# A change to a kernel

A Trainium2 kernel in raw Bass. Each change is traced through the code before it is run; then its result is given, and at the end why.

## The inputs

From the reference program:

~~~python
D_MODEL = 1024
BATCH = 1
SEQ = 256
DEPTH = 1
CHUNK = 64
Q_BLOCK = 128
D_A = D_MODEL // 2
N_A = 64
H_A = D_A // N_A
LORA_W = max(32, int(round(1.8 * D_A ** 0.5 / 32)) * 32)
LORA_A = max(32, int(round(1.8 * D_A ** 0.5 / 32)) * 32)
LORA_G = max(32, int(round(0.6 * D_A ** 0.8 / 32)) * 32)
LNX_EPS = 64e-5
D_B = D_MODEL // 2
HD_B = 64
H_B = D_B // HD_B
D_FF = ((8 * D_MODEL // 3 + 255) // 256) * 256
RMS_EPS = 1e-6
SHIFT_COLS = 3 * D_A + LORA_W + LORA_A + LORA_G
FOX_COLS = 3 * D_B + H_B
IN_COLS = SHIFT_COLS + FOX_COLS + 2 * D_MODEL
GRID_W = 64
CTX_LEN = 256
RET_HEADS = 4
RET_DK = 256
RET_DV = 512
RET_CHUNK = 128
FOURIER_GROUPS = 4
FOURIER_DG = 256
D_FF_2 = 2816
ROPE_BASE = 10000.0
EPS = 1e-6
N_MOD = 9
RET_QK = RET_HEADS * RET_DK
RET_V = RET_HEADS * RET_DV
FOURIER_W = FOURIER_GROUPS * FOURIER_DG
IN_COLS_2 = 2 * RET_QK + 2 * RET_V + FOURIER_W + 2 * D_MODEL
_drawn_inputs = setup_inputs
def setup_inputs(seed=0):
    out = dict(first_inputs(seed))
    for name, value in second_inputs(seed + 1).items():
        if name != "x":
            out[name + "_2"] = value
    return out
def setup_inputs(seed=0):
    import zlib
    import numpy as np
    out = dict(_drawn_inputs(seed))
    spreads = {}
    factors = {'rwkv_w_up': 8.0,
     'rwkv_a0': 5.093,
     'rwkv_k_k': 4.852,
     'rwkv_k_a': 3.773,
     'rwkv_lnx_g': 4.125,
     'rwkv_lnx_b': 8.0,
     'fox_q_norm': 7.586,
     'fox_k_norm': 8.0,
     'ffn2_norm': 2.987,
     'c_ctx_2': 3.62,
     'b_ada_2': 3.15,
     'norm_ffn1_2': 8.0,
     'norm_mix_2': 8.0,
     'ret_gn_w_2': 25.451,
     'norm_ffn2_2': 30.2,
     'norm_final_2': 8.094}
    for name, (base, spread) in spreads.items():
        noise = np.random.default_rng([zlib.crc32(name.encode()), seed]).standard_normal(out[name].shape)
        drawn = base * np.exp(spread * noise) if base else spread * noise
        out[name] = __import__('jax').numpy.asarray(drawn.astype(out[name].dtype))
    for name, factor in factors.items():
        out[name] = (out[name] * factor).astype(out[name].dtype)
    return out
~~~

## The kernel

This version passes the check below. Parts that the changes do not touch are left out, as marked.

~~~python
from contextlib import ExitStack
import numpy as np
import concourse.bass as bass
from concourse import mybir
F32 = mybir.dt.float32
F32R = mybir.dt.float32r
ALU = mybir.AluOpType
ACT = mybir.ActivationFunctionType
AX_X = mybir.AxisListType.X
P = 128
ROWS = 256
DM = 1024
KT = DM // P
# ... lines 14 to 19 left out
NC = ROWS // CH
RH, RDV = 4, 512
# ... lines 22 to 26 left out
PHASE = {}
def _phase(name, marks):
    PHASE[name] = len(MARKS)
# ... lines 30 to 43 left out
_phase("four_in", [1, 2] * 2)
# ... lines 45 to 58 left out
EVEN, ODD = ROWS // 2 + 2, ROWS // 2
BOTH = EVEN + ODD
# ... lines 61 to 93 left out
NORM = {n: k for k, n in enumerate(("na", "nb", "nf", "nc", "nd", "ng", "nh", "ni", "nj"))}
NORM_H = {n: k for k, n in enumerate(("na", "nb", "nc", "nf", "ne", "ng", "nh", "ni"))}
NORM_ACC = {n: k for k, n in enumerate(("na", "nb", "nf", "nc", "ng", "nh", "ni", "nj"))}
# ... lines 97 to 99 left out
for _name, _w in [("n1", 8), ("nm", 8), ("mu", 14), ("w0", 4), ("a0", 4), ("kk", 4), ("ka", 4), ("rk", 4),
                  ("lnxg", 4), ("lnxb", 4), ("fb", 1), ("qn", 1), ("kn", 1), ("n2", 8), ("nf", 8),
# ... lines 102 to 113 left out
def build(nc, stream, xin, params, consts, lora, bada, rope, dft, edge, iota, out):
    with ExitStack() as ctx:
        sems = {}
        def S(name):
            if name not in sems:
                sems[name] = ctx.enter_context(nc.semaphore(name))
            return sems[name]
# ... lines 121 to 142 left out
        NT = sb("NT", [P, KT, ROWS], D0 + 8192)
        NT2 = sb("NT2", [P, KT, ROWS], A0 + 49152)
# ... lines 145 to 162 left out
        LB = sb("LB", [P, RH, 4], off)
# ... lines 164 to 199 left out
        AR = sb("AR", [P, IT, NC, 2, CH], B2)
        BK = sb("BK", [P, IT, NC, 2, CH], C0)
        AV = sb("AV", [P, IT, NC, 2, CH], D0)
# ... lines 203 to 208 left out
        TTNK = sb("TTNK", [P, NC, 2, IT, CH], A0)
        TTR = sb("TTR", [P, NC, 2, IT, CH], A0 + 8192)
        X2 = sb("X2", [P, NC, 2, IT, CH], A0 + 16384)
        ZM = sb("ZM", [P, NC, IT, CH], A0 + 24576)
        BKR = sb("BKR", [P, NC, 2, IT, CH], A0 + 40960)
        AVR = sb("AVR", [P, NC, 2, IT, CH], A0 + 49152)
        WM = sb("WM", [P, NC, IT, CH], A0 + 57344)
# ... lines 216 to 218 left out
        GT = sb("GT", [P, NC - 1, IT, CH], A0 + 24576)
        ST = sb("ST", [P, NC, IT, CH], A0 + 36864)
# ... lines 221 to 235 left out
        RV = sb("RV", [P, 4, RH * RDV], A0 + 16384)
# ... lines 237 to 253 left out
        FX = [[sb(f"FX{q}{r}", [P, 512], o) for r, o in enumerate(oo)]
              for q, oo in enumerate(((A0 + 57408, A0 + 59456), (A0 + 61504, CON0 + CCOLS["lmask"][0] * 4)))]
        DFT = sb("DFT", [P, 2, BOTH + 8], B1)
        ZZ = sb("ZZ", [P, 8, BOTH], A0 + 49152)
        XS = sb("XS", [P, 2, 4, BOTH], A0, F32R)
# ... lines 259 to 266 left out
        M2_HI = sb("M2_HI", [P, KT, ROWS], A0, F32R)
        M2_LO = sb("M2_LO", [P, KT, ROWS], A0 + 8192, F32R)
        SG2 = sb("SG2", [P, 4, ROWS], A0 + 49152)
        MT2 = sb("MT2", [P, 2, 3, ROWS], A0 + 53248)
        PS = ctx.enter_context(nc.psum_tensor("PS", [P, 8, 512], F32))
        BK8 = [PS[:, i] for i in range(8)]
        ADAP = BK8[7]
        def gate_at(t):
            if t < 8:
                return G1[:, t]
            return G2[:, 2 * (t - 8) + 1] if t < 12 else G2[:, 2 * (t - 12)]
        def gate_psum(t):
            if t < 2:
# ... lines 280 to 290 stand in the diff
        NORM_BANK = dict(na=4, nb=3, nf=5, nc=2, nd=3, ng=3, nh=2, ni=2, nj=3)
        def sums(name):
            return BK8[NORM_BANK[name]][:, ROWS:ROWS + (4 if name == "nd" else 2)]
        def spread_of(name):
            return BK8[5][:, 0:512] if name == "nd" else BK8[NORM_BANK[name]][:, 0:ROWS]
        psum_ready = S("psum_ready")
        landed = [S(f"landed{i}") for i in range(RING)]
        hi_done, lo_done = S("hi_done"), S("lo_done")
        ada_used = S("ada_used")
        def raw(s):
            return RAW_OF[("w", s)]
        def split_hi(act, s, j=None, j0=0):
            if s >= NW:
                return
            u = raw(s)
            if s in FOLD:
                act.wait_ge(S("fold"), FOLD[s] + 1)
                act.wait_ge(psum_ready, MARK0[s - RING + 1])
                nc.scalar.activation(W_HI[s % RING][:], WSUM[:, FOLD[s] % 2], ACT.Copy).then_inc(hi_done, 1)
                return
            if j is None:
                act.wait_ge(landed[PLACE[u]], 16 * TURN[u])
                if s >= RING:
                    act.wait_ge(psum_ready, MARK0[s - RING + 1])
            else:
                act.wait_ge(landed[PLACE[u]], (j - j0) * 16 + 16 * TURN[u])
                act.wait_ge(psum_ready, (j - j0) * 12 + MARK0[s - RING + 1])
            nc.scalar.activation(W_HI[s % RING][:], RAW[PLACE[u]][:], ACT.Copy).then_inc(hi_done, 1)
# ... lines 319 to 330 left out
        def two(acc, w_hi, w_lo, x_hi, first, last=False):
# ... lines 332 to 338 left out
        def _(sp):
# ... lines 340 to 343 left out
            def free_raw(u, j=None, j0=0):
# ... lines 345 to 349 left out
                elif kind == "w":
# ... lines 351 to 376 left out
        def _(pool):
# ... lines 378 to 383 left out
            pool.dma_start(XC[:, 1], xin[1]).then_inc(S("ctx_in"), 16)
# ... lines 385 to 393 left out
            pool.wait_ge(S("d_arg"), RH)
            pool.dma_start(DFT[:], dft).then_inc(S("dft_in"), 16)
            pool.wait_ge(S("rscores"), RH)
# ... lines 397 to 399 left out
        def _(pe):
# ... lines 401 to 414 left out
            def norm(name, tmp=NT):
                for k in range(KT):
                    norm_sum(name, k, tmp)
# ... lines 418 to 441 left out
            def ffn(f, name, halves, h_name, then):
# ... lines 443 to 458 left out
                def up(t, s, j=None, j0=0):
# ... lines 460 to 483 left out
                    elif t == 0:
# ... lines 485 to 498 left out
                    for w in range(2):
                        for k in range(KT):
# ... lines 501 to 504 left out
                            elif halves == 1 and (t < FT - 1 or w == 0):
# ... lines 506 to 512 left out
                def down(i, s, j=None, j0=0):
# ... lines 514 to 536 left out
                    if i == 10 and then != "nd":
                        norm(then)
                def down_last(s):
# ... lines 540 to 542 left out
                    for q, t, part in ([(q, 0, None) for q in range(4)] + [(q, 1, False) for q in range(4)] + [(q, 1, True) for q in range(4)] +
# ... lines 544 to 552 left out
                        elif t == 0 and q < 12:
                            pe.wait_ge(S("main_added"), q - 3)
                        elif t == 0:
# ... lines 556 to 566 left out
                        if q == 9:
                            norm(then)
                        if q == 11:
                            norm_spread(then)
                if halves == 2:
                    pe.wait_ge(S("set_up"), 4)
                    pe.wait_ge(S("norm_h"), KT * NORM_H["nf"] + KT)
# ... lines 574 to 593 left out
            def cols(name, banks, rhs_hi, rhs_lo, n, out_sem, kt=KT, tiles=2, first=None, behind=None, only=None, free=None, within={}, tile0=0):
# ... lines 595 to 598 left out
                for s in units if only is None else [s0 + only]:
# ... lines 600 to 618 left out
                    for w, k in ([(w, k) for k in range(kt) for w in range(tiles)] if turns else
# ... lines 620 to 623 left out
                        elif k == 0 and tile >= len(banks):
# ... lines 625 to 660 left out
            def ada(n):
                for m in range(ada_at[0], min(ada_at[0] + n, ADA * 4)):
                    d, j = m // 4, m % 4
                    g, k = d // 4, 2 * (d % 4) + j // 2
                    u = RAW_OF[("a", d)]
                    if m == 0:
                        pe.wait_ge(S("sc_done"), 1)
                    if m % 4 == 0:
                        pe.wait_ge(landed[PLACE[u]], 16 * TURN[u])
                    z = MODR - 2 + MODR * k - 2 * g
                    last = nc.tensor.matmul(ADAP[MODR * j:MODR * (j + 1)], SCZ[:, z:z + MODR], RAW[PLACE[u]][:, j * 512:(j + 1) * 512],
                                            start=(m < 4), stop=(m >= ADA * 4 - 4))
                    if m % 4 == 3:
                        last.then_inc(ada_used, 1)
                ada_at[0] = min(ada_at[0] + n, ADA * 4)
# ... lines 676 to 686 left out
            ada(4)
            norm_spread("nb")
            ada(4)
            xh, xl = (lambda k: H_HI[:, 0, k]), (lambda k: H_LO[:, 0, k])
            cols("fox_qk", [4, 5, 6], xh, xl, ROWS, "fqk_out", first=("norm_hi", "norm_h", KT * NORM_H["nb"]),
                 behind={1: lambda: ada(4), 2: lambda: ada(4), 3: lambda: ada(4)})
# ... lines 693 to 722 left out
            ada(4)
# ... lines 724 to 734 left out
            ada(4)
# ... lines 736 to 741 left out
            ada(4)
# ... lines 743 to 745 left out
            ada(4)
# ... lines 747 to 749 left out
            ada(4)
            rwkv_unit(6)
            ada(4)
# ... lines 753 to 756 left out
            ada(4)
# ... lines 758 to 785 left out
                            last = product(i, 1, r, w, (w + r) % 2, 4 + r)
                    else:
                        for r in range(2):
                            product(i, 0, r, 1 - r, 0, 2)
                            product(i, 1, r, r, 0, 4 + r)
                        for r in range(2):
                            product(i, 0, r, 1 - r, 1, 3)
                        for r in range(2):
                            last = product(i, 1, r, 1 - r, 1, 4 + r)
                last.then_inc(S("tt"), 1)
            def gate(t, k0=0, k1=KT):
                s, w = PHASE["gates"] + t // 2, t % 2
                if k0 == 0:
# ... lines 799 to 805 stand in the diff
                sl = s % RING
                for k in range(k0, k1):
                    c = (w * KT + k) * P
                    last = three(gate_psum(t), W_HI[sl][:, c:c + P], W_LO[sl][:, c:c + P], xh(k), xl(k), k == 0, k == KT - 1)
                if k1 == KT:
                    last.then_inc(psum_ready, 1)
            pe.wait_ge(S("fv_out"), 2)
            gate(0, 0, 4)
            pe.wait_ge(S("bk_ready"), 1)
            pe.wait_ge(S("av_ready"), 1)
            turn(0, 0, BK)
            pe.wait_ge(S("bo_done"), 1)
            products(0)
            turn(0, 1, AV)
            for c in range(1, NC):
# ... lines 821 to 824 left out
            for c in range(NC):
# ... lines 826 to 834 left out
            def scores(h):
# ... lines 836 to 838 left out
                else:
                    pe.wait_ge(S("gate_out"), 2)
# ... lines 841 to 884 left out
            def z_step(n):
                lev, c = 1 + n // 2, 2 * (n % 2)
                pe.wait_ge(S("z_out"), NC + 2 * n)
                if lev == 1:
                    pe.wait_ge(S("xm_init"), c + 2)
                else:
                    pe.wait_ge(S("x_add"), NC * (lev - 2) + c + 2)
# ... lines 892 to 899 left out
            def x_step(n):
                lev, c = 1 + n // 2, 2 * (n % 2)
                pe.wait_ge(S("z_out"), NC + 2 * n + 2)
# ... lines 903 to 930 left out
            ada(4)
# ... lines 932 to 934 left out
            pe.wait_ge(S("gate_out"), 4)
            for n in range(10):
                x_step(n)
                if n < 9:
                    if n:
                        pe.wait_ge(S("gate_out"), min(n + 4, 11))
                    z_step(n + 1)
                if n < NH:
                    if n + 1 < NH:
                        scores(n + 1)
                    turn_probs(n)
                ada(4 if n % 2 else 8)
                gate(n + 4)
                if n < NH:
                    values(n)
            def fox(m):
                s, w = PHASE["fox_proj"] + m // 4, m % 4
                if w == 0:
# ... lines 953 to 962 stand in the diff
                    last = three(fox_psum(m), W_HI[sl][:, c:c + P], W_LO[sl][:, c:c + P], YB_HI[:, k], YB_LO[:, k], k == 0, k == 3)
                last.then_inc(psum_ready, 1)
            def sa_step(c):
                pe.wait_ge(S("x_add"), 4 * NC + c + 1)
                if c:
                    pe.wait_ge(S("state"), c)
                    pe.wait_ge(S("gt_out"), c)
                    pe.wait_ge(S("sa_even"), c)
                    pe.wait_ge(S("sa_odd"), c)
                for i in range(IT):
                    o = slice(i * CH, (i + 1) * CH)
                    for p0 in (0, CH):
                        last = nc.tensor.matmul(BK8[2][p0:p0 + CH, o], X2[p0:p0 + CH, c, 1, i], WM[p0:p0 + CH, c, i],
# ... lines 976 to 981 left out
            def gt_step(c):
                pe.wait_ge(S("x_add"), 4 * NC + c + 1)
# ... lines 984 to 998 left out
                last.then_inc(S("st"), 1)
            def y_step(c):
                pe.wait_ge(S("sa_even"), c + 1)
                pe.wait_ge(S("sa_odd"), c + 1)
                for i0, carried in ((0, False), (0, True), (1, True), (1, False)):
                    for i in (i0, i0 + 2):
                        for q in range(2):
                            p0 = CH * q
                            y = BK8[i // 2][p0:p0 + CH, (i % 2) * ROWS + c * CH:(i % 2) * ROWS + (c + 1) * CH]
                            if carried and c:
                                last = nc.tensor.matmul(y, ST[p0:p0 + CH, c, i], AR[p0:p0 + CH, i, c, 1], start=(i0 == 1), stop=(i0 == 0))
                            elif not carried:
                                last = nc.tensor.matmul(y, AVR[:, c, q, i], TTR[:, c, q, i], start=(i0 == 0 or c == 0), stop=(i0 == 1 or c == 0))
# ... lines 1012 to 1033 stand in the diff
            state_step(2)
            y_step(2)
            fox(1)
            sa_step(3)
            fox(2)
            y_step(3)
# ... lines 1040 to 1049 stand in the diff
            cols("rwkv_proj", [0, 1, 2, 3], lambda k: YA_HI[:, k], lambda k: YA_LO[:, k], ROWS, "oa_out", kt=4, tiles=4, first=("ya_split", 0),
                 behind={0: lambda: (ada(4), norm_spread("nf")), 1: lambda: ada(4)})
            pe.wait_ge(S("ob_out"), 8)
            cols("out", [4, 6, 3, 1], lambda k: M_HI[:, k], lambda k: M_LO[:, k], ROWS, "x_out1", first=("m_split", 0), behind={0: lambda: ada(4)})
            norm_sum("nc", 0)
            norm_sum("nc", 6)
            keep_clock(1, 0)
            norm_sum("nc", 7)
            keep_clock(1, 0)
            norm_spread("nc")
            keep_clock(2, 0)
            ffn(1, "ffn2", 1, "nc", "nd")
            ffn(2, "ffn3", 2, "ne", "ng")
            def ret_q_free(tile):
                if 2 <= tile < 6:
                    pe.wait_ge(S("down_added"), 256 + 3 + tile)
                elif tile >= 6:
                    pe.wait_ge(S("rq_out"), 4)
            cols("ret_q", [0, 1, 4, 5, 6, 7, 4, 5], xh, xl, ROWS, "rq_out", first=("norm_hi", "norm_h", KT * NORM_H["ng"]),
                 behind={1: lambda: norm("nh", NT3), 2: lambda: norm_spread("nh")}, free=ret_q_free)
# ... lines 1070 to 1075 left out
            def beside(n):
                if n < 4:
                    rows("four_in", 2, [(0, 0), (0, P)], [4, 5], "fx_out", only=n)
                else:
                    if n == 4:
                        pe.wait_ge(S("fx_out"), 4)
                    cols("ret_g", [4, 5], xh, xl, ROWS, "rg_out", only=n - 4)
            for h in range(RH + 1):
                if h < RH:
# ... lines 1085 to 1095 left out
                beside(2 * h)
# ... lines 1097 to 1099 left out
                if h < RH:
                    pe.wait_ge(S("pt_out"), h + 1)
                    if h == 0:
                        pe.wait_ge(S("rv_out"), 16)
                    for i in range(4):
                        for kt in range(4):
                            last = nc.tensor.matmul(BK8[2 + i // 2][:, (i % 2) * ROWS:(i % 2 + 1) * ROWS],
                                                    RV[:, kt, h * RDV + i * P:h * RDV + (i + 1) * P], PT[:, kt],
                                                    start=(kt == 0), stop=(kt == 3))
                    last.then_inc(S("pv_done"), 1)
                if h == RH:
                    beside(2 * h + 1)
                if h >= 1:
                    pe.wait_ge(S("tile_sum"), 2 * h)
                    nc.tensor.matmul(BK8[7][:, 0:ROWS], con("ones"), SQ[:, 0], start=True, stop=True).then_inc(S("rvar_sum"), 1)
                if h < RH:
# ... lines 1116 to 1134 stand in the diff
                    for k in range(2):
                        last = nc.tensor.matmul(BK8[g % 2][:, o:o + n], DFT[:, k, o:o + P], ZZ[:, 2 * g + k, o:o + n], start=(k == 0), stop=(k == 1))
                if g < 3:
                    last.then_inc(S("xm"), 1)
            for q in range(8):
                last = nc.tensor.matmul(BK8[1][0:4, BOTH:BOTH + EVEN], DFT[:, q % 2, BOTH + 3 - q // 2:BOTH + 7 - q // 2], ZZ[:, q, 0:EVEN], start=(q == 0), stop=(q == 7))
            last.then_inc(S("xm"), 1)
            def four(s):
                wait_unit(s)
                sl = s % RING
                for w in range(2):
                    m = 2 * FOLD[s] + w
                    if m >= 3:
                        pe.wait_ge(S("of_out"), m - 2)
# ... lines 1149 to 1182 left out
        def _(act):
# ... lines 1184 to 1186 left out
            def square(name, half, k, sem, v, tmp=NT):
                act.wait_ge(S(sem), v)
                A(tmp[:, k], XC[:, half, k], ACT.Square).then_inc(S("norm_sq"), 1)
# ... lines 1190 to 1192 left out
            def round_rows(name, half, k, shift=None, tmp=NT):
                act.wait_ge(S("norm_t"), KT * NORM_H[name] + k + 1)
                if shift is None:
                    ins = A(H_HI[:, half, k], tmp[:, k], ACT.Copy)
                else:
                    ins = A(H_HI[:, half, k], tmp[:, k], ACT.Identity, bias=MOD[:, shift[0] + k, shift[1]:shift[1] + 1])
                ins.then_inc(S("norm_hi"), 1)
            def ffn(f, name, halves, behind={}):
                n = halves * ROWS
                s0 = PHASE[name]
                def silu(t, mark, j=None, j0=0):
# ... lines 1204 to 1207 left out
                    if halves == 1:
                        gs = (0, 1, 1, 2)[f] * (2 * FT - 1) + 2 * t + 1
                        A(SILU[:, t % 2, ROWS:512], BK8[2 * (t % 2)][:, ROWS:512], ACT.Copy).then_inc(S("low_out"), 1)
                        if t < FT - 1:
                            act.wait_ge(psum_ready, mark + 1 if j is None else (j - j0) * 12 + mark + 1)
                            A(PROD[:, t % 2, ROWS:512], BK8[2 * (t % 2) + 1][:, ROWS:512], ACT.Copy).then_inc(S("low_out"), 1)
# ... lines 1214 to 1237 left out
                if halves == 2:
                    act.wait_ge(S("mod_tr"), 2)
                    A(MROWS[1][:], BK8[0], ACT.Copy).then_inc(S("mod_rows"), 1)
# ... lines 1241 to 1244 left out
            for k in range(KT):
                square("na", 0, k, f"x_in{k // 4}", 16)
# ... lines 1247 to 1255 left out
            for k in range(KT):
                square("nb", 0, k, "down_added", 80 + k + 1)
# ... lines 1258 to 1262 left out
            for t in range(8):
# ... lines 1264 to 1266 left out
                A((FQ, FK)[t // 4][:, t % 4], BK8[4 + t % 3][:, 0:ROWS], ACT.Copy).then_inc(S("fqk_out"), 1)
# ... lines 1268 to 1300 left out
            A(GG[:], pair(2), ACT.Copy).then_inc(S("gg_done"), 1)
# ... lines 1302 to 1330 left out
            A(AV[:, :, :, 0], AR[:, :, :, 0], ACT.Copy).then_inc(S("av_a"), 1)
            act.wait_ge(S("v_cen"), 1)
            A(AV[:, :, :, 1], pair(0).rearrange("p i (c t) -> p i c t", c=NC), ACT.Copy).then_inc(S("av_ready"), 1)
            for r in range(2):
                act.wait_ge(psum_ready, MARK0[PHASE["fox_v"]] + 2 + r)
                A(FV[:, r], BK8[5 + r], ACT.Copy).then_inc(S("fv_out"), 1)
            split_hi(act, PHASE["gates"] + 1)
            g0 = PHASE["gates"]
            def gate_copy(t):
                act.wait_ge(psum_ready, MARK0[g0] + t + 1)
                A(GRAW[:, t] if t < 8 else gate_at(t), gate_psum(t), ACT.Copy).then_inc(S("gate_out"), 1)
            def gate_out(t):
                act.wait_ge(psum_ready, MARK0[g0] + t + 1)
                A(gate_at(t), gate_psum(t), ACT.Sigmoid).then_inc(S("gate_out"), 1)
            def w_copy(c):
                act.wait_ge(S("w"), c + 1)
                A(WM[:, c].rearrange("p i v -> p (i v)"), BK8[c % 2][:, 0:ROWS], ACT.Copy).then_inc(S("w_out"), 1)
            for q in range(8):
                act.wait_ge(S("tr"), q + 1)
                A((BKR, AVR)[q % 2][:, q // 2].rearrange("p q i v -> p q (i v)"), PS[:, 0:2, 0:ROWS], ACT.Copy).then_inc(S("tr_out"), 1)
            w_copy(0)
            w_copy(1)
            act.wait_ge(S("tt"), NC)
# ... lines 1354 to 1359 left out
            A(MROWS[0][:], ADAP, ACT.Copy).then_inc(S("mod_rows"), 1)
# ... lines 1361 to 1373 left out
            gate_copy(3)
            for h in range(NH):
                if h % 2 == 0:
                    split_hi(act, g0 + 3 + h // 2)
                if h + 1 < NH:
                    soft(h + 1)
                act.wait_ge(S("prt"), h + 1)
                if h >= 2:
                    act.wait_ge(S("fox_o"), h - 1)
                A(PRT[:, h % 2].rearrange("p (r b q) -> p b r q", r=3, b=2), PS[:, 0:2, 0:3 * CH].rearrange("p b (r q) -> p b r q", r=3), ACT.Copy).then_inc(S("prt_out"), 1)
                gate_copy(h + 4)
                p0 = 64 * (h % 2)
                act.wait_ge(S("fox_o"), h + 1)
# ... lines 1387 to 1397 stand in the diff
                A(AVR[CH:P, c, 1].rearrange("p i v -> p (i v)"), BK8[2][CH:P, 0:ROWS], ACT.Copy).then_inc(S("sa_odd"), 1)
            sa_odd(0)
            for c in range(1, NC):
                act.wait_ge(S("gt"), c)
                A(GT[:, c - 1].rearrange("p i v -> p (i v)"), BK8[(6, 4, 5)[c - 1]][:, 0:ROWS], ACT.Copy).then_inc(S("gt_out"), 1)
            split_hi(act, PHASE["fox_proj"])
            gate_out(14)
            sa_odd(1)
            split_hi(act, PHASE["fox_proj"] + 1)
            gate_out(15)
# ... lines 1408 to 1421 stand in the diff
            for m in range(KT):
                if m == 4:
                    split_hi(act, PHASE["rwkv_proj"] + 3)
                    act.wait_ge(S("norm_spread"), NORM["nf"] + 1)
                    A(RSF[:], spread_of("nf"), ACT.Copy).then_inc(S("rsf"), 1)
                act.wait_ge(S("m_sum"), m + 1)
                A(M_HI[:, m], gate_at(2 * m), ACT.Copy).then_inc(S("m_hi"), 1)
            def gates(name, dst, banks, out_sem, used_sem):
                s0 = PHASE[name]
                m0 = MARK0[s0]
                for t in range(16):
                    if t % 2 == 0:
                        split_hi(act, s0 + t // 2 + 2)
# ... lines 1435 to 1438 left out
            def out_square(phase, name, sem):
# ... lines 1440 to 1443 left out
                for k in range(4):
                    square(name, 0, k, sem, k + 1)
                split_hi(act, PHASE[phase] + 5)
                for k in range(4, KT):
                    square(name, 0, k, sem, k + 1)
# ... lines 1449 to 1452 left out
            def round_nf(k0):
                for k in range(k0, k0 + 4):
                    round_rows("nf", 1, k, (0, 1), NT2)
            ffn(1, "ffn2", 1, {2: lambda: round_nf(0), 3: lambda: round_nf(4)})
            for k in range(KT):
                square("nd", 0, k, "down_added", 168 + k + 1)
# ... lines 1459 to 1464 left out
            for k in range(KT):
                square("ng", 0, k, "main_added", k + 1)
            root("ng")
            for k in range(2):
                square("nh", 1, k, "down_added", 256 + k + 1, NT3)
            for k in range(KT):
                round_rows("ng", 0, k, (24, 0))
                if k < 6:
                    square("nh", 1, k + 2, "down_added", 256 + k + 3, NT3)
# ... lines 1474 to 1482 left out
            for h in range(RH):
                split_hi(act, s0 + h + 2)
                for w in range(2):
                    act.wait_ge(S("rk_x"), 2 * h + w + 1)
                    A(RK[:, 1, 2 * h + w], BK8[(2 * h + w) % 4][:, ROWS:512], ACT.Copy).then_inc(S("rk_out"), 1)
# ... lines 1488 to 1491 left out
            for q in range(4):
                split_hi(act, s0 + 2 * q + 2)
                split_hi(act, s0 + 2 * q + 3)
                for r in range(4):
                    act.wait_ge(psum_ready, MARK0[s0 + 2 * q + 1] + r + 1)
                    A(RV[:, r, 512 * q:512 * (q + 1)], BK8[[4, 5, 6, 7, 0, 1, 2, 3][(4 * q + r) % 8]], ACT.Copy).then_inc(S("rv_out"), 1)
            def beside(n):
                split_hi(act, PHASE["four_in"] + n + 2)
                beside_out(n)
            def beside_out(n):
                if n < 4:
                    for r in range(2 if n % 2 else 0):
                        act.wait_ge(psum_ready, MARK0[PHASE["four_in"] + n] + r + 1)
                        A(FX[n // 2][r][:], BK8[4 + r], ACT.Copy).then_inc(S("fx_out"), 1)
                    return
                for t in (2 * n - 8, 2 * n - 7):
                    if t >= 2:
                        act.wait_ge(S("rg_used"), t - 1)
                    act.wait_ge(psum_ready, MARK0[PHASE["ret_g"]] + t + 1)
                    A(SGG[:, t % 2], BK8[4 + t % 2][:, 0:ROWS], ACT.Silu).then_inc(S("rg_out"), 1)
            for h in range(RH + 1):
                if h < RH:
# ... lines 1514 to 1519 left out
                split_hi(act, PHASE["four_in"] + 2 * h + 2)
                if h == RH:
                    beside_out(2 * h)
                if h >= 1:
                    act.wait_ge(S("ro_c"), h)
                    A(SQ[:], RO[:, 4 * (h - 1):4 * h], ACT.Square).then_inc(S("rvar_in"), 1)
                if h < RH:
                    beside_out(2 * h)
                    act.wait_ge(S("pv_done"), h + 1)
                    A(RO[:, 4 * h:4 * h + 4], pair(2), ACT.Copy).then_inc(S("ro_out"), 1)
                if h >= 1:
                    act.wait_ge(S("rvar_sum"), h)
                    if h >= 2:
                        act.wait_ge(S("rn_rec"), h - 1)
                    A(RST[:, 0], BK8[7][:, 0:ROWS], ACT.Sqrt, scale=1.0 / RDV, bias=par("epsr")).then_inc(S("rvar_rt"), 1)
                if h < RH:
# ... lines 1536 to 1544 stand in the diff
                if s in FOLD:
                    for w in range(2):
                        m = 2 * FOLD[s] + w
                        if m >= 3:
                            act.wait_ge(S("of_out"), m - 2)
                        act.wait_ge(psum_ready, MARK0[s] + w + 1)
                        A(YE[:, m % 3], BK8[FOUR_BANK[0][m % 3]][:, EVEN:2 * EVEN], ACT.Copy)
                        A(YO[:, m % 3, 0:ODD], BK8[FOUR_BANK[1][m % 3]][:, ODD:2 * ODD], ACT.Copy).then_inc(S("yo_out"), 1)
                    return
                n = s - PHASE["ret_proj"] - (0 if s < PHASE["ret_proj2"] else 2)
                act.wait_ge(psum_ready, MARK0[s] + 1)
                A(OR[:, n], BK8[2 + n % 2][:, 0:ROWS], ACT.Copy).then_inc(S("or_out"), 1)
            for s in LATE_UNITS:
                split_hi(act, s + 2)
# ... lines 1559 to 1565 left out
            for k in range(KT):
                square("nj", 0, k, "down_added", 344 + k + 1)
            root("nj")
        @block.vector
        def _(dve):
# ... lines 1571 to 1576 left out
            def add_squares(name, k, tmp=NT):
                dve.wait_ge(S("norm_sq"), KT * NORM[name] + k + 1)
                if k > 1:
                    dve.wait_ge(S("norm_acc"), 5 * NORM_ACC[name] + k - 1)
                V.tensor_tensor(tmp[:, 0], tmp[:, 0], tmp[:, k], ALU.add).then_inc(S("norm_acc"), 1)
# ... lines 1582 to 1584 left out
            def rest(name, half, k, shift=None, tmp=NT):
                dve.wait_ge(S("norm_hi"), KT * NORM_H[name] + k + 1)
                hi = H_HI[:, half, k].bitcast(F32)
                if shift is None:
                    ins = V.tensor_tensor(H_LO[:, half, k], tmp[:, k], hi, ALU.subtract)
                else:
                    ins = V.scalar_tensor_tensor(out=H_LO[:, half, k], in0=tmp[:, k], scalar=MOD[:, shift[0] + k, shift[1]:shift[1] + 1],
# ... lines 1592 to 1596 left out
            def norm(name, half, gain, shift=None, tmp=NT):
                reciprocal(name)
                norm_rows(name, half, gain, shift, tmp)
            def norm_rows(name, half, gain, shift=None, tmp=NT, between=None):
# ... lines 1601 to 1605 left out
                for k in range(KT):
                    rest(name, half, k, shift, tmp)
# ... lines 1608 to 1621 left out
            def ffn(f, name, halves, gate, then, behind={}):
# ... lines 1623 to 1660 left out
                def add(i, ms, mark, j=None, j0=0):
                    for m in ms:
# ... lines 1663 to 1670 left out
                        if i == 10 and 2 <= m <= 6 and then != "nd":
                            add_squares(then, m - 1)
# ... lines 1673 to 1721 left out
            for k in range(1, 6):
                add_squares("na", k)
# ... lines 1724 to 1728 left out
            V.tensor_tensor(SQW[:, :, 3], par("nf", 0, 8), par("nf", 0, 8), ALU.mult).then_inc(S("set_up"), 1)
# ... lines 1730 to 1747 left out
            def out_add(name, banks, gate, sem, then, between={}):
                s0 = PHASE[name]
                for m in range(KT):
# ... lines 1751 to 1755 left out
                    for k in {5: (1, 2, 3), 6: (4, 5)}.get(m, ()):
                        add_squares(then, k)
# ... lines 1758 to 1765 left out
            def shift(t):
                dst = LOR[:, t] if t < 2 else (K_, R_, V_)[(t - 2) // 4][:, (t - 2) % 4]
                dve.wait_ge(S("pre_out"), t + 1)
                V.scalar_tensor_tensor(out=dst, in0=BK8[[6, 4, 5][t % 3]][:, 0:ROWS], scalar=OMU[:, t:t + 1], in1=PRE[:, t, 0:ROWS],
                                       op0=ALU.mult, op1=ALU.add).then_inc(S("shift_out"), 1)
# ... lines 1771 to 1778 left out
            shift(0)
            shift(1)
            inverse_root("fqk", P)
            split_lo(dve, r0 + 3)
            shift(2)
            shift(3)
# ... lines 1785 to 1794 left out
            shift(4)
            shift(5)
# ... lines 1797 to 1808 left out
            shift(6)
            shift(7)
# ... lines 1811 to 1816 left out
            shift(8)
            shift(9)
# ... lines 1819 to 1825 left out
            link(V.tensor_tensor_scan(STB[0:NH], F4[:], F3[:], 0.0, ALU.mult, ALU.add))
            V.tensor_copy(STB[CH:CH + NH], STB[0:NH]).then_inc(S("lf_cum"), 1)
            split_lo(dve, r0 + 7)
            dve.wait_ge(S("shift_out"), 10)
            for i in range(IT):
                last = V.scalar_tensor_tensor(out=TM2[:, i], in0=R_[:, i], scalar=par("rk", i), in1=K_[:, i],
                                              op0=ALU.mult, op1=ALU.mult)
            last.then_inc(S("bon_in"), 1)
            shift(10)
            shift(11)
            by_chunk = (lambda x: x.rearrange("p i (c t) -> p i c t", c=NC))
            dve.wait_ge(S("ex"), 3)
            dve.wait_ge(S("kk_norm"), 1)
# ... lines 1839 to 1848 stand in the diff
            V.tensor_tensor(BK[:, :, :, 0], by_chunk(KK[:]), by_chunk(LS[:]), ALU.mult).then_inc(S("bk_ready"), 1)
            split_lo(dve, g0)
            dve.wait_ge(S("stat_bc"), 2)
            V.scalar_tensor_tensor(out=FK[:], in0=pair(2), scalar=par("kn"), in1=FK[:], op0=ALU.mult, op1=ALU.mult).then_inc(S("fk_norm"), 1)
            dve.wait_ge(S("bon_sum"), 1)
            dve.wait_ge(S("shift_out"), 14)
            V.tensor_tensor(BO[:], V_, pair(2), ALU.mult).then_inc(S("bo_done"), 1)
            dve.wait_ge(S("tables_in"), 64)
            for c in range(NC):
                dve.wait_ge(S("tt"), c + 1)
                V.tensor_tensor(TTNK[:, c], PS[:, 2:4, 0:ROWS].rearrange("p q (i n) -> p q i n", n=CH),
                                con("tmask")[:, 0:CH].unsqueeze(1).unsqueeze(1).to_broadcast([P, 2, IT, CH]), ALU.mult).then_inc(S("tt_out"), 1)
                V.tensor_tensor(TTR[:, c], PS[:, 4:6, 0:ROWS].rearrange("p q (i n) -> p q i n", n=CH),
# ... lines 1862 to 1878 left out
            for c in range(0, NC, 2):
                V.tensor_tensor(X2[:, c, 1], TTNK[:, c, 0], con("l0t").unsqueeze(1).to_broadcast([P, IT, CH]), ALU.mult)
            for c in range(1, NC, 2):
# ... lines 1882 to 1892 left out
            V.tensor_tensor(X2[:, :, 1], X2[:, :, 1], con("eye").unsqueeze(1).unsqueeze(1).to_broadcast([P, NC, IT, CH]),
# ... lines 1894 to 1897 left out
            def z_mask(n):
                dve.wait_ge(S("z"), NC + n + 1)
# ... lines 1900 to 1905 left out
            dve.wait_ge(S("xm_init"), NC)
# ... lines 1907 to 1933 left out
                V.tensor_copy(AVR[0:CH, c, 0].rearrange("p i v -> p (i v)"), BK8[2][0:CH, 0:ROWS]).then_inc(S("sa_even"), 1)
            def state(c):
# ... lines 1936 to 1940 left out
                pc = PC[:].rearrange("p i (c t) -> p i c t", c=NC)[:, :, c, CH - 1:CH].to_broadcast([P, IT, CH])
                V.tensor_tensor(ST[:, c + 1], grow, pc, ALU.mult).then_inc(S("state"), 1)
            def ob(m):
                dve.wait_ge(psum_ready, MARK0[PHASE["fox_proj"]] + m + 1)
                V.tensor_tensor(gate_at(2 * m + 1), gate_at(2 * m + 1), fox_psum(m), ALU.mult).then_inc(S("ob_out"), 1)
            sa_even(0)
            state(0)
            dve.wait_ge(S("fo_out"), NH)
            link(V.tensor_copy(YB_HI[:], YB[:]))
            V.tensor_tensor(YB_LO[:], YB[:], YB_HI[:].bitcast(F32), ALU.subtract).then_inc(S("yb_split"), 1)
            sa_even(1)
            split_lo(dve, PHASE["fox_proj"])
            dve.wait_ge(S("state"), 1)
            state(1)
            sa_even(2)
            split_lo(dve, PHASE["fox_proj"] + 1)
            dve.wait_ge(S("state"), 2)
            state(2)
# ... lines 1959 to 1964 stand in the diff
            dve.wait_ge(S("stat_in"), 4)
            link(V.tensor_copy(YY[:], pair(0)))
# ... lines 1967 to 1977 stand in the diff
            for h in range(2):
                two_ = slice(2 * h, 2 * h + 2)
                for i in (2 * h, 2 * h + 1):
                    last = V.scalar_tensor_tensor(out=YY[:, i], in0=YY[:, i], scalar=par("lnxg", i), in1=BO[:, i], op0=ALU.mult, op1=ALU.add)
                link(last)
                link(V.tensor_tensor(YY[:, two_], YY[:, two_], GG[:, two_], ALU.mult))
                link(V.tensor_copy(YA_HI[:, two_], YY[:, two_]))
                V.tensor_tensor(YA_LO[:, two_], YY[:, two_], YA_HI[:, two_].bitcast(F32), ALU.subtract).then_inc(S("ya_split"), 1)
                if h == 0:
                    ob(5)
            reciprocal("nf")
            split_lo(dve, PHASE["rwkv_proj"] + 1)
            ob(6)
            ob(7)
            split_lo(dve, PHASE["out"])
            for m in range(KT):
# ... lines 1994 to 1996 left out
                dve.wait_ge(S("ob_out"), m + 1)
# ... lines 1998 to 2005 left out
            norm("nc", 0, lambda k: par("n2", k))
            def scale_nf(k0):
                dve.wait_ge(S("rsf"), 1)
                for k in range(k0, k0 + 4):
                    scale("nf", 1, k, lambda k: GAIN[:, 1, k:k + 1], NT2, cols_=RSF[:])
            def rest_nf(k0):
                for k in range(k0, k0 + 4):
                    rest("nf", 1, k, (0, 1), NT2)
            ffn(1, "ffn2", 1, half_, "nd", {1: lambda: scale_nf(0), 2: lambda: scale_nf(4), 3: lambda: rest_nf(0), 4: lambda: rest_nf(4)})
            V.tensor_tensor(NFG[:], GAIN[:, 0], par("nf", 0, 8), ALU.mult)
# ... lines 2016 to 2031 left out
            for k in range(KT):
                scale("nd", 0, k, lambda k: par("nf", k), XC[:, 0], "nd_x", cols_=spread_of("nd")[:, 0:ROWS])
# ... lines 2034 to 2039 left out
            for m in range(KT):
# ... lines 2041 to 2045 left out
                if 2 <= m <= 6:
                    add_squares("ng", m - 1)
# ... lines 2048 to 2065 left out
            for k in range(1, 6):
                add_squares("nh", k, NT3)
# ... lines 2068 to 2100 left out
            for h in range(RH):
# ... lines 2102 to 2118 left out
            for h in range(RH):
# ... lines 2120 to 2138 left out
            def beside(n):
                split_lo(dve, PHASE["four_in"] + n + 2)
            def gate_out(n):
                if n < 4:
                    return
                for t in (2 * n - 8, 2 * n - 7):
                    dve.wait_ge(S("rg_out"), t + 1)
                    V.scalar_tensor_tensor(out=RO[:, t], in0=SGG[:, t % 2], scalar=par("gn", t), in1=RO[:, t],
                                           op0=ALU.mult, op1=ALU.mult).then_inc(S("rg_used"), 1)
            decay_arg(0)
            for h in range(RH + 1):
                if h < RH:
# ... lines 2151 to 2167 left out
                if h < RH - 1:
                    decay_arg(h + 1)
                if h < RH:
                    beside(2 * h)
# ... lines 2172 to 2176 left out
                if h >= 1:
                    dve.wait_ge(S("rvar_in"), h)
                    tile_sum(SQ)
                if h == RH:
                    beside(2 * h)
                gate_out(2 * h)
                if h == RH:
                    dve.wait_ge(S("pv_done"), RH)
                    dve.wait_ge(S("rg_used"), 8)
                    r_split(0)
                    r_split(1)
                if h >= 1:
                    dve.wait_ge(S("rvar_rt"), h)
                    V.reciprocal(RST[:, 1], RST[:, 0]).then_inc(S("rn_rec"), 1)
# ... lines 2191 to 2198 stand in the diff
            V.memset(YO[:], 0.0)
            gate_out(10)
            beside(11)
            for g in range(4):
                if g == 2:
                    gate_out(11)
                    dve.wait_ge(S("rg_used"), 16)
                    r_split(3)
                dve.wait_ge(S("xm"), g + 1)
                link(V.tensor_copy(X_HI[:, g], BK8[g % 2][:, 0:BOTH]))
                V.tensor_tensor(X_LO[:, g], BK8[g % 2][:, 0:BOTH], X_HI[:, g].bitcast(F32), ALU.subtract).then_inc(S("xm_out"), 1)
            V.tensor_copy(XE[:], BK8[1][0:4, BOTH:BOTH + EVEN]).then_inc(S("xm_out"), 1)
            def fold(n):
                a, b = (raw(PHASE[f"four{n // 2}"] + h) for h in range(2))
# ... lines 2213 to 2237 left out
            norm("ni", 0, lambda k: GAIN[:, 4, k:k + 1], (48, 0))
# ... lines 2239 to 2272 left out
def _stream(i):
# ... lines 2274 to 2290 left out
    def even_odd(x):
        return x.reshape(DM, RH, P, 2).transpose(0, 1, 3, 2).reshape(DM, DM)
# ... lines 2293 to 2302 left out
    ada = _ada_units(w["w_ada_2"][0])
    assert len(out) == NW and len(ada) == ADA + MACS
    return np.ascontiguousarray(np.stack([out[n] if kind == "w" else ada[n] for kind, n in ORDER] + ada[ADA:]))
def _params(i):
# ... lines 2307 to 2311 left out
    for name, key, n in (("n1", "ffn1_norm", 8), ("nm", "mix_norm", 8), ("w0", "rwkv_w0", 4), ("a0", "rwkv_a0", 4),
                         ("kk", "rwkv_k_k", 4), ("ka", "rwkv_k_a", 4), ("rk", "rwkv_r_k", 4), ("lnxg", "rwkv_lnx_g", 4),
                         ("lnxb", "rwkv_lnx_b", 4), ("n2", "ffn2_norm", 8), ("nf", "final_norm", 8),
# ... lines 2315 to 2370 left out
def _dft_table():
# ... lines 2372 to 2375 left out
    return np.ascontiguousarray(t.reshape(2, P, BOTH + 8).transpose(1, 0, 2)).astype(np.float32)
# ... lines 2377 to 2395 left out
~~~

## The check

Each version is built for the chip and then run in the instruction-level simulator with its race detector on. The run must end, and the outputs must be finite and agree with the reference within bounds. A version can fail by a data race, a semaphore race, a deadlock, NaN or inf, wrong values, a read of memory that it has not written, or a refusal by the build. The simulator fills memory that was never written with NaN and refuses most reads of bytes that still belong to an earlier tile.

## Change 1, to the kernel above

~~~diff
--- before.py
+++ after.py
@@ -280,11 +280,12 @@
                 return BK8[6][:, t * ROWS:(t + 1) * ROWS]
             if t < 4:
                 return BK8[2 + t][:, 0:ROWS]
-            if 11 <= t < 14:
+            if 11 <= t < 15:
                 return ADAP[:, 0:ROWS]
-            return BK8[2 + t % 2][:, ROWS:512] if t < 14 else BK8[6 - 2 * (t % 2)][:, 0:ROWS]
+            return BK8[2 + t % 2][:, ROWS:512] if t < 14 else BK8[4][:, 0:ROWS]
         def fox_psum(m):
-            return BK8[(5, 6, 4, 5, 6, 4, 6, 4)[m]][:, 0:ROWS]
+            return BK8[(5, 6, 4, 7, 6, 4, 7, 6)[m]][:, 0:ROWS]
+        DFT_BANK = (6, 2, 3, 0, 1, 7, 6, 2)
         FOUR_BANK = ((4, 5, 6), (0, 1, 7))
         def pair(b):
             return PS[:, b:b + 2].rearrange("p b (i n) -> p (b i) n", n=ROWS)
@@ -799,7 +800,7 @@
                     wait_unit(s)
                     if t == 11:
                         pe.wait_ge(S("mod_out"), 1)
-                    elif 12 <= t < 14:
+                    elif 12 <= t < 15:
                         pe.wait_ge(S("gate_out"), t)
                     elif 4 <= t < 11:
                         pe.wait_ge(S("z_out"), NC + 2 * min(t - 3, 9) + 2)
@@ -953,10 +954,10 @@
                     wait_unit(s)
                 if m == 0:
                     pe.wait_ge(S("yb_split"), 1)
-                if 1 <= m <= 2:
-                    pe.wait_ge(S("gate_out"), 14 + m)
-                elif m >= 3:
-                    pe.wait_ge(S("ob_out"), m - 2 if m < 6 else m - 1)
+                if m == 2:
+                    pe.wait_ge(S("gate_out"), 16)
+                elif m >= 4:
+                    pe.wait_ge(S("ob_out"), m - 2)
                 sl = s % RING
                 for k in range(4):
                     c = (w * 4 + k) * P
@@ -1012,22 +1013,18 @@
                 if c == NC - 1:
                     last.then_inc(S("y"), 1)
             pe.wait_ge(S("fo_out"), NH)
-            pe.wait_ge(S("gate_out"), 14)
             sa_step(0)
             for c in range(1, NC):
                 gt_step(c)
-            ada(4)
-            pe.wait_ge(S("gt_out"), NC - 1)
             gate(14, 0, 4)
             state_step(0)
             y_step(0)
-            ada(4)
             gate(14, 4, KT)
             sa_step(1)
+            pe.wait_ge(S("gt_out"), NC - 1)
             gate(15, 0, 4)
             state_step(1)
             y_step(1)
-            ada(4)
             gate(15, 4, KT)
             sa_step(2)
             fox(0)
@@ -1040,10 +1037,10 @@
             fox(3)
             stat((YS,), 2, "var", 4)
             fox(4)
+            pe.wait_ge(S("ob_out"), 1)
+            norm("nf", NT2)
             spread(2, "var")
             fox(5)
-            pe.wait_ge(S("ob_out"), 4)
-            norm("nf", NT2)
             fox(6)
             fox(7)
             ada(4)
@@ -1116,19 +1113,19 @@
                     beside(2 * h + 1)
             pe.wait_ge(S("dft_in"), 16)
             for q in range(8):
-                if q == 1:
+                if q == 5:
                     pe.wait_ge(S("rvar_rt"), RH)
-                if q >= 2:
-                    pe.wait_ge(S("zz_out"), q - 1)
+                if q >= 6:
+                    pe.wait_ge(S("zz_out"), q - 5)
                 for k in range(2):
-                    last = nc.tensor.matmul(BK8[6 + q % 2][:, 0:BOTH], FX[q // 4][k][:, q % 4 * P:(q % 4 + 1) * P], DFT[:, k, 0:BOTH],
+                    last = nc.tensor.matmul(BK8[DFT_BANK[q]][:, 0:BOTH], FX[q // 4][k][:, q % 4 * P:(q % 4 + 1) * P], DFT[:, k, 0:BOTH],
                                             start=(k == 0), stop=(k == 1))
                 last.then_inc(S("zz"), 1)
             beside(10)
             for g in range(4):
                 if g == 2:
                     beside(11)
-                pe.wait_ge(S("zz_out"), 2 * g + 2)
+                pe.wait_ge(S("zz_out"), max(2 * g + 2, 4 + g))
                 if g >= 2:
                     pe.wait_ge(S("xm_out"), g - 1)
                 for o, n in ((0, EVEN), (EVEN, ODD)):
@@ -1387,11 +1384,11 @@
                 A(YB[p0:p0 + 64, h // 2], BK8[0][p0:p0 + 64, ROWS:2 * ROWS], ACT.Copy).then_inc(S("fo_out"), 1)
             split_hi(act, g0 + 7)
             act.wait_ge(S("scores"), NH)
+            gate_out(12)
             A(G1[:], GRAW[:], ACT.Sigmoid).then_inc(S("gate_sig"), 1)
             odd = G2[:].rearrange("p (c a) n -> p c a n", a=2)[:, :, 1]
-            act.wait_ge(S("gate_out"), 12)
+            act.wait_ge(S("gate_out"), 13)
             A(odd, odd, ACT.Sigmoid).then_inc(S("gate_sig"), 1)
-            gate_out(12)
             gate_out(13)
             def sa_odd(c):
                 act.wait_ge(S("sa"), c + 1)
@@ -1408,14 +1405,12 @@
             sa_odd(2)
             load_sqrt()
             split_hi(act, PHASE["rwkv_proj"])
-            for k in range(4):
+            for k in range(KT):
                 square("nf", 1, k, "ctx_in", 16, NT2)
             sa_odd(3)
             act.wait_ge(S("y"), 1)
             A(YS[:], pair(0), ACT.Square).then_inc(S("stat_in"), 1)
             stat_root("var", 2, 1.0 / 64, par("epsl", rows=64))
-            for k in range(4, KT):
-                square("nf", 1, k, "ctx_in", 16, NT2)
             root("nf")
             split_hi(act, PHASE["rwkv_proj"] + 1)
             split_hi(act, PHASE["out"])
@@ -1536,9 +1531,10 @@
                     beside(2 * h + 1)
             for q in range(8):
                 if q == 2:
-                    beside(2 * RH + 1)
+                    beside_out(2 * RH + 1)
                 act.wait_ge(S("zz"), q + 1)
-                A(ZZ[:, q], BK8[6 + q % 2][:, 0:BOTH], ACT.Copy).then_inc(S("zz_out"), 1)
+                A(ZZ[:, q], BK8[DFT_BANK[q]][:, 0:BOTH], ACT.Copy).then_inc(S("zz_out"), 1)
+            split_hi(act, PHASE["four_in"] + 2 * RH + 3)
             beside(10)
             beside(11)
             def proj_out(s):
@@ -1839,10 +1835,10 @@
             V.scalar_tensor_tensor(out=AR[:, :, :, 0], in0=by_chunk(KK[:]), scalar=-1.0, in1=by_chunk(TMP[:]),
                                    op0=ALU.mult, op1=ALU.mult).then_inc(S("ar_a"), 1)
             split_lo(dve, r0 + 8)
+            shift(12)
+            shift(13)
             dve.wait_ge(S("stat_bc"), 2)
             V.scalar_tensor_tensor(out=FQ[:], in0=pair(0), scalar=par("qn"), in1=FQ[:], op0=ALU.mult, op1=ALU.mult).then_inc(S("fq_norm"), 1)
-            shift(12)
-            shift(13)
             V.tensor_tensor(AR[:, :, :, 1], by_chunk(R_), by_chunk(PC[:]), ALU.mult)
             V.tensor_tensor(BK[:, :, :, 1], by_chunk(K_), by_chunk(LS[:]), ALU.mult)
             link(V.tensor_tensor(KK[:], KK[:], AA[:], ALU.mult))
@@ -1959,6 +1955,8 @@
             dve.wait_ge(S("gate_sig"), 2)
             dve.wait_ge(S("gate_out"), 16)
             ob(0)
+            for k in range(1, 6):
+                add_squares("nf", k, NT2)
             sa_even(3)
             ob(1)
             split_lo(dve, PHASE["rwkv_proj"])
@@ -1967,11 +1965,7 @@
             ob(2)
             ob(3)
             inverse_root("var")
-            for k in range(1, 4):
-                add_squares("nf", k, NT2)
             ob(4)
-            for k in range(4, 6):
-                add_squares("nf", k, NT2)
             dve.wait_ge(S("stat_bc"), STAT["var"] + 1)
             dve.wait_ge(S("bo_bias"), 1)
             link(V.tensor_tensor(YY[:], YY[:], pair(2), ALU.mult))
@@ -2191,8 +2185,11 @@
                     dve.wait_ge(S("rn_rec"), h)
                     V.tensor_tensor(ro, ro, RST[:, 1].unsqueeze(1).to_broadcast([P, 4, ROWS]), ALU.mult).then_inc(S("rn_done"), 1)
                     dve.wait_ge(S("rn_done"), h)
+                if h == RH:
+                    gate_out(2 * h + 1)
                 beside(2 * h + 1)
-                gate_out(2 * h + 1)
+                if h < RH:
+                    gate_out(2 * h + 1)
             dve.wait_ge(S("rg_used"), 12)
             r_split(2)
             beside(10)
~~~

### Trace

1. Hunks in order.
   - `gate_psum`: gate 14 moves from bank 6 to bank 7, gate 15 stays in bank 4. `fox_psum` becomes banks 5,6,4,7,6,4,7,6. `DFT_BANK` is new.
   - `gate`: `gate_out` >= t now also for t = 14.
   - `fox`: waits become `gate_out` 16 at m=2 and `ob_out` m-2 from m=4.
   - PE after the x steps: `gate_out` 14 and three `ada(4)` are removed, and the `gt_out` wait moves before gate 15.
   - `norm("nf", NT2)` moves before `spread(2, "var")`, with `ob_out` >= 1.
   - DFT loop: banks and `rvar_rt`/`zz_out` waits change. The `xm` waits change to max(2g+2, 4+g).
   - ACT: `gate_out(12)` moves ahead of the sigmoids.
   - ACT: all eight "nf" squares into `NT2` now come before `sa_odd(3)`.
   - ACT: DFT copies use the new banks, and one `split_hi` moves later.
   - DVE: `shift(12)`/`shift(13)` move earlier. All "nf" `add_squares` move before `sa_even(3)`. `gate_out(2 * h + 1)` moves ahead of `beside` at h = RH.

2. Gate banks. Bank 7 holds gates 11 to 14. Gate 14 waits `gate_out` >= 14, so gate 13 has been read. Gate 15 in bank 4 follows `gt_out` >= 3, which covers `gt_step(2)` in bank 4. Both close on their own waits.

3. Does dropping `gate_out` 14 expose `sa_step(0)` in bank 2? Gates 4, 6, 8 and 10 sit in that bank's upper half. `gate(13)` already waited for `gate_out` >= 13, so the copy of gate 10 has completed. No exposure there.

4. Are the removed `ada(4)` calls real work? In the x loop, n=1 needs `gate_out` >= 5, and ACT copies `ADAP` to `MROWS[0]` before `gate_copy(3)`. Any `ada` matmul after gate 11 would also accumulate into gate data in bank 7. On those lines the count is exhausted before the removed calls, and `min(ada_at[0] + n, ADA * 4)` makes them empty.

5. Fox banks.
   - fox(0), bank 5, and fox(1), bank 6, follow `gt_out` 3.
   - fox(2), bank 4, needs gate 15 read: `gate_out` 16.
   - fox(3), bank 7, needs gate 14 read, which that same wait covers.
   - fox(4), bank 6, after fox(1): `ob_out` 2.
   - fox(5), bank 4, after fox(2): `ob_out` 3.
   - fox(6), bank 7, after fox(3): `ob_out` 4.
   - fox(7), bank 6, after fox(4): `ob_out` 5.
   
   All match m-2. The "nf" sums in bank 5 need fox(0) read: `ob_out` 1 gives it. The bank that `stat` uses is not printed.

6. The moved squares. Which bytes does `NT2` occupy? `NT2 = sb("NT2", [P, KT, ROWS], A0 + 49152)` is 8 x 256 x 4 = 8192 bytes, so slice k takes 1024 bytes at A0 + 49152 + 1024k. `AVR = sb("AVR", [P, NC, 2, IT, CH], A0 + 49152)` starts at the same address. CH is 64: `p0 in (0, CH)` covers the halves of P, and slices `BK8[2][CH:P, 0:ROWS]` fill IT x CH = 256 columns, so IT is 4 and NC is 4. One chunk of `AVR` is 2 x 4 x 64 x 4 = 2048 bytes. Chunk c is therefore exactly `NT2` slices 2c and 2c+1:
   - k = 0,1: chunk 0
   - k = 2,3: chunk 1
   - k = 4,5: chunk 2
   - k = 6,7: chunk 3

7. When is each chunk dead? The old code squared k = 0..3 before `sa_odd(3)`. `sa_odd(2)` waits `sa` >= 3, and PE issues `sa_step(2)` after `state_step(1)` and `y_step(1)`. Matmuls complete in program order, so chunks 0 and 1 have been read. The old k = 4..7 came after `act.wait_ge(S("y"), 1)`, whose increment is on the last matmul of `y_step(3)`. That wait was the guard for chunks 2 and 3.

8. After the change, ACT runs `sa_odd(2)`, `load_sqrt()`, `split_hi`, then squares 0..7, with `square` waiting only on `ctx_in` >= 16, the load of the second half of `XC`. Could `split_hi(act, PHASE["rwkv_proj"])` hold ACT until chunk 2 or 3 is dead? It waits for a `psum_ready` mark of an earlier unit. A mark late enough to cover `y_step(3)` would need `sa_odd(3)`, which ACT issues afterwards: `y_step` has `pe.wait_ge(S("sa_odd"), c + 1)`. So it cannot cover chunk 3.

9. Chunk 3 by hand. ACT writes `NT2[:, 6]` and `NT2[:, 7]`, that is `AVR[:, 3, 0]` and `AVR[:, 3, 1]` on all 128 partitions. Afterwards `sa_odd(3)` rewrites only `AVR[CH:P, 3, 1]` and `sa_even(3)` only `AVR[0:CH, 3, 0]`. The other halves, value rows copied from `PS` in the `tr` loop, are now squares of `XC`. `y_step(3)` reads `AVR[:, c, q, i]` at c = 3 over all partitions, so its data is wrong on every schedule.

10. Is there also an unordered pair? `state_step(2)` and `y_step(2)` come on PE after `sa_step(2)`. `y_step(2)` waits `sa_even` >= 3 and `sa_odd` >= 3, then reads `AVR[:, 2, q, i]`. ACT squares 4 and 5 write those bytes right after `sa_odd(2)` signals. No printed wait makes ACT wait for `y_step(2)`, and none makes PE wait for `norm_sq` before it. DVE's `sa_even(2)` writes `AVR[0:CH, 2, 0]`, the bytes of square 4, and ACT does not wait on `sa_even` either. The read and the writes on three engines are unordered.

11. DVE order. `add_squares("nf", 1..5)` waits for `norm_sq` before `sa_even(3)`, so it is ordered after squares 0..5. Square 6 covers `AVR[0:CH, 3, 0]`, also written by `sa_even(3)`. The wait for square k=5 gives count k+1 = 6 and does not include square 6, so this is another unordered write pair. No cycle arises, since the squares need nothing from DVE that comes behind these adds.

12. DFT section. Banks 6,2,3,0,1,7,6,2 for q = 0..7: q=5 in bank 7 waits `rvar_rt` RH, q=6 needs `zz_out` 1, q=7 needs `zz_out` 2, which is q-5. For the ZZ products, g=0 in bank 0 needs q=3 read (`zz_out` 4), and g=1 in bank 1 needs q=4 read (`zz_out` 5). The max gives 4 and 5. These close.

13. `gate_out(12)` on ACT now precedes `gate_out` >= 13, which its own increment meets. DVE's `shift(12)`/`shift(13)` move ahead of the `stat_bc` wait; their neighbours on PE are not printed.

14. Forecast. The fault is the overlap of `NT2` with `AVR` once the `y` wait no longer precedes squares 4..7. Chunk 3 is corrupted on every schedule. The first meeting, though, is the unordered one at chunk 2, squares 4 and 5 against `y_step(2)` and `sa_even(2)`, which the race detector should report before any output is compared. Wrong values are the second possibility.

Verdict before the run: it fails with a data race (chance of passing: 3 in 100).

### Result

The version failed with a data race.

~~~text
RaceCondition: Single-core race (core 0)
WRITE(NT2_65) without proper synchronization with prior op WRITE(AVR_117) which is DVE instruction #486, but this WRITE is only synchronized with DVE instructions through #485.
Prior Instruction I-10460 : DVE TensorCopy wait:S[sa]>=3 out=[dt.float32@AVR_117_set+1024:[[2048, 64], [1, 256]]] in=[dt.float32@PS_set+1024:[[4096, 64], [1, 256]]]  update:S[sa_even]++1
Current Instruction I-8778 : ACT Activation wait:S[ctx_in]>=16 out=[dt.float32@NT2_65_set+1024:[[2048, 128], [1, 256]]] in=[dt.float32@XC_59_set+3072:[[4096, 128], [1, 256]], 0, 1, 0] func=ActivationFunctionType.Square  update:S[norm_sq]++1
~~~

## Trying a fix

Step 10 found this fault. DVE I-10460, waiting `sa` >= 3, is `sa_even(2)` writing `AVR` chunk 2. ACT I-8778 is square k = 4: `XC` offset 3072 = 2048 + 4 x 256, `NT2` offset 1024. The `y` wait must again precede squares 4 to 7.

~~~diff
--- before.py
+++ after.py
@@ -1406,5 +1406,5 @@
             load_sqrt()
             split_hi(act, PHASE["rwkv_proj"])
-            for k in range(KT):
+            for k in range(4):
                 square("nf", 1, k, "ctx_in", 16, NT2)
             sa_odd(3)
@@ -1412,4 +1412,6 @@
             A(YS[:], pair(0), ACT.Square).then_inc(S("stat_in"), 1)
             stat_root("var", 2, 1.0 / 64, par("epsl", rows=64))
+            for k in range(4, KT):
+                square("nf", 1, k, "ctx_in", 16, NT2)
             root("nf")
             split_hi(act, PHASE["rwkv_proj"] + 1)
@@ -1956,5 +1958,5 @@
             dve.wait_ge(S("gate_out"), 16)
             ob(0)
-            for k in range(1, 6):
+            for k in range(1, 4):
                 add_squares("nf", k, NT2)
             sa_even(3)
@@ -1967,4 +1969,6 @@
             inverse_root("var")
             ob(4)
+            for k in range(4, 6):
+                add_squares("nf", k, NT2)
             dve.wait_ge(S("stat_bc"), STAT["var"] + 1)
             dve.wait_ge(S("bo_bias"), 1)
~~~

Squares 4 to 7 follow `y` >= 1, so chunks 2 and 3 are dead. Adds 4 and 5 must move too, or DVE would block `sa_even(3)`, which `y` needs. The earlier `norm("nf", NT2)` closes no cycle: `stat` and `fox(4)` precede it, and DVE adds before waiting for `spread`. The main risk is a hidden fault in the moved shifts or the unprinted bank uses. Chance of passing: 72 in 100.

The patched version passed the check.

The run confirms that the patched order passes with the change's other hunks kept, none of which was tested alone; it was not run on a chip. The try's claim that the earlier `norm("nf", NT2)` closes no cycle rests partly on left-out lines, among them the bodies of `norm_sum` and `stat`. The two buffers still share their bytes; the patch puts the conflicting uses in order, but adds more order than needed. The cause's "must again precede squares 4 to 7" is true of 6 and 7 only: 4 and 5 could follow `sa_odd(3)`, with adds 4 and 5 after `sa_even(3)`. The early place of squares 4 to 7 is given up.

## Why change 1 failed

An overwrite of shared bytes must be ordered after the other engines' writes and their last read; the addresses show the sharing. Before the change, the `y` wait gave that order for squares 4 to 7. The Trainium skill's architecture page says engines run in parallel and synchronize only through semaphores. A chip would be harmed as well: squares 6 and 7 precede `y_step(3)`, which reads those bytes.

The trace in hindsight. The forecast was right. Steps 6, 7 and 10 decided it: the shared base, the lost `y` guard, and square 4 against `sa_even(2)`, exactly the reported pair.

Step 1 names one semaphore wrongly: the waits that become max(2g+2, 4+g) are on `zz_out`, as step 12 has them, and not on `xm`. This does not touch the forecast.

Step 12 checks the waits within the DFT section only. The earlier readers of banks 0 to 3 are partly in left-out lines.

Step 4 rests on left-out lines: the value of `ADA` and the wait before the `MROWS[0]` copy are not printed. Steps 5 and 13 leave the bank of `stat` and the PE neighbours of the shifts open; the patched version keeps those edits and passed in the simulator, though no run tested them alone.

The corruption of chunk 3 (step 9) and the unordered square 6 (step 11) follow from the code, but the failing run stopped at the race and did not show them. The patched version has neither, since squares 6 and 7 wait for `y`.

To carry over. When writes into an aliased buffer move ahead of a semaphore wait, map each slice to the other buffer's bytes and find the wait, chain of waits or explicit drain that orders it after every write of the old contents and after their last read.
